# A change to a kernel

A Trainium2 kernel in raw Bass. Each change is traced through the code before it is run; then its result is given, and at the end why.

## The inputs

From the reference program:

~~~python
D_MODEL = 1024
BATCH = 1
SEQ = 512
DEPTH = 2
N_A_LAYERS = DEPTH // 2
N_B_LAYERS = DEPTH - N_A_LAYERS
EPS = 1e-6
A_HEADS = 8
A_DK = 128
A_DV = 256
A_QK_W = A_HEADS * A_DK
A_V_W = A_HEADS * A_DV
A_CONV_CH = 2 * A_QK_W + A_V_W
A_IN_W = A_CONV_CH + A_V_W + 2 * A_HEADS
CONV_W = 4
CHUNK = 64
B_Q_HEADS = 32
B_KV_HEADS = 4
B_GROUP = B_Q_HEADS // B_KV_HEADS
B_HD = 64
B_W = B_Q_HEADS * B_HD
B_KV_W = B_KV_HEADS * B_HD
WINDOW = 128
BLOCK = 128
N_BUCKETS = 32
MAX_DIST = 128
N_MIXERS = 2
POOL_WINDOWS = (2, 4, 8, 16)
N_POOL_GROUPS = len(POOL_WINDOWS)
POOL_GROUP_DIM = D_MODEL // N_POOL_GROUPS
CONV_KERNEL = 31
D_FF = ((8 * D_MODEL // 3 + 255) // 256) * 256
RMS_EPS = 1e-6
LN_EPS = 1e-5
FFN_RESIDUAL_WEIGHT = 0.5
N_POOL_LAYERS = len(range(0, DEPTH, N_MIXERS))
N_CONV_LAYERS = len(range(1, DEPTH, N_MIXERS))
_drawn_inputs = setup_inputs
def setup_inputs(seed=0):
    out = dict(first_inputs(seed))
    for name, value in second_inputs(seed + 1).items():
        if name != "x":
            out[name + "_2"] = value
    return out
def setup_inputs(seed=0):
    import zlib
    import numpy as np
    out = dict(_drawn_inputs(seed))
    spreads = {}
    factors = {'a_norm': 2.756,
     'a_o_gain': 4.891,
     'kv_norm': 8.0,
     'k_gain': 8.0,
     'b_norm': 8.0,
     'b_q_gain': 8.0,
     'b_sinks': 64.0,
     'pool_b_2': 200.0,
     'conv_b_pw1_2': 200.0,
     'conv_b_dw_2': 200.0,
     'conv_ln_b_2': 200.0,
     'conv_b_pw2_2': 200.0,
     'norm_g_2': 8.0,
     'ffn_w_in_2': 4.272,
     'ffn_w_out_2': 4.262,
     'pool_w_2': 2.956,
     'pool_scale_2': 32.184,
     'conv_w_pw1_2': 35.339,
     'conv_w_dw_2': 35.662,
     'conv_ln_g_2': 64.0,
     'conv_w_pw2_2': 26.998}
    for name, (base, spread) in spreads.items():
        noise = np.random.default_rng([zlib.crc32(name.encode()), seed]).standard_normal(out[name].shape)
        drawn = base * np.exp(spread * noise) if base else spread * noise
        out[name] = __import__('jax').numpy.asarray(drawn.astype(out[name].dtype))
    for name, factor in factors.items():
        out[name] = (out[name] * factor).astype(out[name].dtype)
    return out
~~~

## The kernel

This version passes the check below. Parts that the changes do not touch are left out, as marked.

~~~python
import math
from contextlib import ExitStack
import numpy as np
import concourse.bass as bass
from concourse import mybir
F32 = mybir.dt.float32
F32R = mybir.dt.float32r
ACT = mybir.ActivationFunctionType
ALU = mybir.AluOpType
P = 128
D = 1024
T = 512
# ... lines 13 to 47 left out
TILES = A_TILES + "II" + B_TILES
T_KV = len(A_TILES)
T_B = T_KV + 2
T_FF = [len(TILES)]
# ... lines 52 to 54 left out
T_FF.append(len(TILES))
TILES += FF_TILES
T_FF.append(len(TILES))
# ... lines 58 to 62 left out
T_FF.append(len(TILES))
TILES += FF_TILES
CHUNKS = {"I": 2, "O": 8, "F": 8, "P": 8}
def weight_slots():
    slots, last = [], 1
    for t in range(len(TILES)):
        first = next((x for x in T_FF if x <= t < x + len(FF_ORDER)), None)
# ... lines 70 to 79 left out
        last = slots[-1]
# ... lines 81 to 84 left out
CHUNK_CREDIT, SPLIT_CREDIT, IN_CREDIT, OUT_CREDIT = 1, 2, 4, 8
def chunks_before(t):
    return sum(CHUNKS[k] for k in TILES[:t])
def in_before(t):
    return 2 * TILES[:t].count("I") + 8 * TILES[:t].count("F")
# ... lines 90 to 108 left out
    def wait(self, eng, name, i=0):
        eng.wait_ge(self.sem, i * self.n + (self.n + self.pos[name] + 1))
    def before(self, eng, name, i=0):
# ... lines 112 to 135 left out
def build(nc, x, a_norm, a_w_in, a_conv, a_A_log, a_dt_bias, a_o_gain, a_w_out, kv_norm, w_kv,
# ... lines 137 to 140 left out
    with ctx:
# ... lines 142 to 279 left out
        in_free = sem("in_free")
# ... lines 281 to 323 left out
        def round_tile(act, t, i=None, period=0):
            act.wait_ge(raw_loaded[t % 2], at(lambda u: 16 * (u // 2 + 1), t, i, period))
            if t >= 2 or i is not None:
                act.wait_ge(chunk_done, at(lambda u: chunks_before(u - 1) + CHUNK_CREDIT, t, i, period))
            nc.scalar.activation(w_hi[:, weight_slot(t)], w_raw[:, t % 2], ACT.Copy).then_inc(hi_done, 1)
        def split_tile(dve, t, i=None, period=0):
            dve.wait_ge(hi_done, at(lambda u: u + 1, t, i, period))
            nc.vector.tensor_tensor(w_lo[:, weight_slot(t)], w_raw[:, t % 2], w_hi[:, weight_slot(t)].bitcast(F32),
                                    ALU.subtract).then_inc(lo_done, 1)
        def arriving(pe, h_from, wh, wl, banks, read=None, behind={}):
            for k in range(KC):
                pe.wait_ge(h_ready, h_from + k + 1)
                for c in range(2):
# ... lines 337 to 342 left out
                    elif c == 1 and read is not None:
# ... lines 344 to 353 left out
        def pe_tile(pe, t, i=None, period=0, h_from=None, all_free=False, between=None, read=None, behind={}):
# ... lines 355 to 357 left out
            if kind == "I":
                bank = 2 * ((in_before(t) // 2) % 2)
                pe.wait_ge(in_free, at(in_before, t, i, period) + (IN_CREDIT if all_free else IN_CREDIT - 2))
# ... lines 361 to 398 left out
        def in_all_free(eng, t, i=None, period=0):
            eng.wait_ge(in_free, at(in_before, t, i, period) + IN_CREDIT)
# ... lines 401 to 491 left out
        def act_h(act, q, after={}):
# ... lines 493 to 497 left out
        def act_gained(act, m, q, t, gain, last=None, before_last=None):
            for n in range(KC):
# ... lines 500 to 503 left out
                if n == KC - 1 and last is not None and m != POOL_STAT:
                    round_tile(act, last)
# ... lines 506 to 660 left out
            gates_dve.done("be", v.tensor_tensor(g["beta_exp"][:], g["beta_exp"][:], g["beta"][:], ALU.mult))
# ... lines 662 to 665 left out
        def pe_filler(pe, tiles, i=None, period=0, h_from=None):
            def parts():
                for u in tiles:
                    pe.wait_ge(lo_done, at(lambda w: w + 1 + SPLIT_CREDIT, u, i, period))
                    wh, wl = w_hi[:, weight_slot(u)], w_lo[:, weight_slot(u)]
                    if h_from is not None and u == tiles[0]:
                        pe.wait_ge(in_free, in_before(u) + IN_CREDIT - 2)
# ... lines 673 to 676 left out
                    if TILES[u] == "F":
                        pe.wait_ge(pair_ready, pairs_before(u) + 1)
                        buf = pairs_before(u) % 2
                        for n in range(8):
                            pe.wait_ge(in_free, in_before(u) + (n - 1 + IN_CREDIT))
# ... lines 682 to 690 left out
                    for c in range(2):
                        pe.wait_ge(in_free, at(in_before, u, i, period) + (c - 1 + IN_CREDIT))
# ... lines 693 to 850 left out
        def act_take_q(act, c, i):
# ... lines 852 to 858 left out
            elif not isinstance(i, int):
                n_dve.before(act, f"cv{c + 6}{TAPS - 1}", i)
            nc.scalar.activation(conv_in[:, c % 2, TAPS - 1:], ps[:, c % 2], ACT.Copy).then_inc(in_free, 1)
# ... lines 862 to 864 left out
        def act_a_first(act):
            n_act.begin(act, n_act.n)
            round_tile(act, 1)
            for c in (0, 1):
                act_take_q(act, c, -1)
            round_tile(act, 2)
# ... lines 871 to 873 left out
            round_tile(act, 3)
# ... lines 875 to 879 left out
            round_tile(act, 4)
# ... lines 881 to 884 left out
        def act_a(act, i):
            fn = nc.scalar.activation
            last, held = last_pair(i), held_pair(i)
            def take_z(c):
                t, r, period = a_tile_at(c // 2, i)
                wait_chunk(act, t, c % 2, r, period)
                fn(z_gate[:, c], ps[:, c % 2], ACT.Silu).then_inc(in_free, 1)
# ... lines 892 to 894 left out
            def rounded(k):
                if last:
                    k = {1: None, 2: 2, 3: 3, 4: None, 5: 4, 6: 5, 7: None}[k]
                    if k is not None:
                        round_tile(act, T_KV - 6 + k)
                elif held and k >= 6:
                    if k == 6:
                        round_tile(act, *a_tile_at(0, i + 1))
                else:
                    round_tile(act, *a_tile_at(k, i))
# ... lines 905 to 955 left out
            for c in range(TC):
# ... lines 957 to 963 left out
                elif c == 2:
# ... lines 965 to 997 left out
            if last:
                round_tile(act, T_KV)
            else:
                round_tile(act, *a_tile_at(1 if held else 0, i + 1))
# ... lines 1002 to 1007 left out
        def dve_tap(dve, c, j, i, n=None):
            v = nc.vector
            if j == 0:
# ... lines 1011 to 1014 left out
                dve.wait_ge(in_free, at(in_before, t, r, period) + (2 + IN_CREDIT))
# ... lines 1016 to 1028 left out
        def dve_a_first(dve):
# ... lines 1030 to 1033 left out
            split_tile(dve, 1)
            dve.wait_ge(conv_pad, 1)
            convolved(0)
            split_tile(dve, 2)
            dve_gates(dve)
            convolved(2)
            split_tile(dve, 3)
# ... lines 1041 to 1043 left out
            split_tile(dve, 4)
            convolved(6)
        def dve_a(dve, i):
# ... lines 1047 to 1052 left out
            def split(k):
                if last:
                    k = {1: None, 2: 2, 3: 3, 4: None, 5: 4, 6: 5, 7: None}[k]
                    if k is not None:
                        split_tile(dve, T_KV - 6 + k)
                elif held and k >= 6:
                    if k == 6:
                        split_tile(dve, *a_tile_at(0, i + 1))
                else:
                    split_tile(dve, *a_tile_at(k, i))
            def held_adds(n):
                if last and n >= 0:
                    t = T_KV - 4 + n // 8
                    wait_chunk(dve, t, n % 8)
                    dve.wait_ge(in_free, in_before(t) + n % 8 + IN_CREDIT)
                    v.tensor_tensor(xT[:, n % 8], xT[:, n % 8], ps[:, n % 2], ALU.add).then_inc(in_free, 1)
# ... lines 1069 to 1111 left out
            for l in lv:
# ... lines 1113 to 1116 left out
                elif l == 2:
# ... lines 1118 to 1125 left out
                elif l == 2 and not last:
# ... lines 1127 to 1166 left out
            for a in heads:
                t, r, period = a_tile_at(a, i)
                for d in range(2):
                    dve.wait_ge(in_free, at(in_before, t, r, period) + (d + 1 + IN_CREDIT))
# ... lines 1171 to 1193 left out
            if held:
                split_tile(dve, *a_tile_at(1, i + 1))
# ... lines 1196 to 1202 left out
            if last:
                add_chunks(dve, t, range(4, 8), r, period)
                split_tile(dve, T_KV)
# ... lines 1206 to 1216 left out
            split_tile(dve, 4 + NA, i, NA)
            add_chunks(dve, t + 1, range(4, 8), r, period)
        NB = 2 * len("IIO")
# ... lines 1220 to 1285 left out
        def act_kv(act):
            fn = nc.scalar.activation
            round_tile(act, T_B)
            for c in range(2):
                act.wait_ge(in_free, in_before(T_KV) + c + 1 + IN_CREDIT)
# ... lines 1291 to 1295 left out
            round_tile(act, T_B + 1)
# ... lines 1297 to 1302 left out
            round_tile(act, T_B + 2)
# ... lines 1304 to 1315 left out
        def dve_kv(dve):
# ... lines 1317 to 1321 left out
            split_tile(dve, T_KV + 1)
            dve_widen(dve, 1)
            dve_copied(dve, 1)
            def taken(c):
                wait_chunk(dve, T_KV + c // 2, c % 2)
                v.tensor_tensor(kvf[:, c], ps[:, c], n_rstd[:], ALU.mult).then_inc(in_free, 1)
            taken(0)
            taken(1)
            split_tile(dve, T_B)
# ... lines 1331 to 1338 left out
            split_tile(dve, T_B + 1)
# ... lines 1340 to 1353 left out
            split_tile(dve, T_B + 2)
# ... lines 1355 to 1360 left out
        def b_out_tile(j, pp):
            return (T_B + 4 + 3 * pp, j) if pp == 0 or not last_step(j, pp) else (T_FF[0] - 1, None)
        def last_step(j, pp):
            return isinstance(j, int) and 2 * j + pp == B_STEPS - 1
        def held_step(j, pp):
            return isinstance(j, int) and 2 * j + pp == B_STEPS - 2
        T_HELD = T_FF[0] - 2
        def pe_q_squares(pe, j, pp, bank=2):
# ... lines 1369 to 1373 left out
        def pe_b(pe, j, pp):
# ... lines 1375 to 1377 left out
            fill = pe_filler(pe, (T_HELD,)) if last else pe_filler(pe, (T_B + 2 + 3 * pp, T_B + 3 + 3 * pp), j, NB)
# ... lines 1379 to 1393 left out
            def turn(b):
# ... lines 1395 to 1399 left out
                else:
                    if last:
                        out_all_free(pe, T_FF[0] - 1)
                    elif pp == 0:
                        out_all_free(pe, T_B + 2, j, NB)
                    else:
                        out_all_free(pe, T_B + 2 + 3, j, NB)
# ... lines 1407 to 1417 left out
                        lo = B_HD * odd
                        ins = mm(ps[lo:lo + B_HD, 6 + b // 2, (b % 2) * 256:(b % 2) * 256 + 256], v_cur[:, b - half],
                                 probs_T[:, b % 2, half, odd::2, :], start=half == 0, stop=half == n - 1)
                m(f"pv{b}", ins)
            scores(0)
            fill(2 if last else 4)
            scores(1)
            fill(4)
            turn(0)
            scores(2)
            fill(3 if last else 4)
            values(0)
            turn(1)
            scores(3)
            fill(4)
            values(1)
            turn(2)
            fill(3)
            values(2)
            if last:
                in_all_free(pe, T_FF[0])
                pe_warm(2, 0)
            fill(2)
            turn(3)
            if not last:
                pe_q_squares(pe, j, pp)
            fill(3)
            if last:
                pe_warm(1, 0)
            values(3)
            if last:
                pe_warm(2, 0)
            else:
                fill(8)
                fill(0)
            t, i = b_out_tile(j, pp)
            if not held_step(j, pp):
                pe_tile(pe, t, i, NB)
        def act_q_take(act, c, t, i, j, pp):
            wait_chunk(act, t, c, i, NB)
            q_act.done(f"sq{c}{pp}", nc.scalar.activation(q_sq[:, c], ps[:, c], ACT.Square))
            nc.scalar.activation(q_cur[:, 1 - pp, c], ps[:, c], ACT.Copy).then_inc(in_free, 1)
        def act_z_take(act, c, t, i, pp):
            wait_chunk(act, t, c, i, NB)
            nc.scalar.activation(zb_gate[:, 1 - pp, c], ps[:, c], ACT.Silu).then_inc(in_free, 1)
        def act_q_hi(act, j, pp):
            b_pe.wait(act, f"S3{pp}", j)
            for c in range(2):
                q_act.wait(act, f"sq{c}{pp}", j)
                q_act.done(f"hi{c}{pp}", nc.scalar.activation(q_hi[:, pp, c], q_sq[:, c], ACT.Copy))
        def act_q_root(act, j, pp, bank=2, meanwhile=None):
            for c in range(2):
                q_pe.wait(act, f"ss{c}{pp}", j)
                q_act.done(f"ln{c}{pp}", nc.scalar.activation(q_sq[:, c], ps[:, bank + c], ACT.Ln, bias=eps[:, 0:1], scale=1.0 / B_HD))
            if meanwhile is not None:
                meanwhile()
            for c in range(2):
                q_act.wait(act, f"ln{c}{pp}", j)
                q_act.done(f"rq{c}{pp}", nc.scalar.activation(q_sq[:, c], q_sq[:, c], ACT.Exp, scale=-0.5))
        def act_group(act, j):
            if not isinstance(j, int) or j:
                b_pe.wait(act, "pv31", j - 1)
            b_act.done("kc1", nc.scalar.activation(
                k_cur[:], k_rev[:, bass.ds(j, 1), :].rearrange("p o t -> p (o t)"), ACT.Copy))
            b_act.done("vc1", nc.scalar.activation(
                v_cur[:], v_rev[:, :, bass.ds(j, 1), :].rearrange("p q o d -> p q (o d)"), ACT.Copy))
        def act_b(act, j, pp):
            fn = nc.scalar.activation
            t = T_B + 2 + 3 * pp
            last = last_step(j, pp)
            m = lambda name, ins: b_act.done(f"{name}{pp}", ins)
            def exps(b):
                b_dve.wait(act, f"neg{b}{pp}", j)
                for hh in range(4):
                    p = probs[:, b % 2, hh, 0:width(b)]
                    ins = fn(p, p, ACT.Exp, bias=small["neg"][:, b % 2, hh:hh + 1], accum_out=small["sum"][:, b % 2, hh:hh + 1])
                m(f"ex{b}", ins)
                b_dve.wait(act, f"sd{b}{pp}", j)
                m(f"se{b}", fn(small["sinke"][:, b % 2], small["sinkd"][:, b % 2], ACT.Exp))
            def copy(b):
# ... lines 1498 to 1504 stand in the diff
            exps(2)
            if not last:
                act_q_take(act, 0, t, j, j, pp)
            copy(1)
            exps(3)
            if not last:
                act_q_take(act, 1, t, j, j, pp)
                act_q_hi(act, j, pp)
            copy(2)
            if last:
                round_tile(act, T_FF[0])
            else:
                round_tile(act, t + 2, j, NB)
            copy(3)
            def operand():
                for c in range(2):
                    b_dve.wait(act, f"gt{c}{pp}", j)
                    fn(a_hi[:, pp, c], zb_gate[:, pp, c], ACT.Copy).then_inc(a_hi_ready, 1)
            if last:
                operand()
            else:
                act_q_root(act, j, pp, meanwhile=operand)
                act_z_take(act, 0, t + 1, j, pp)
# ... lines 1528 to 1534 stand in the diff
                q_dve.done(f"lo{c}{pp}", nc.vector.tensor_tensor(q_lo[:, c], q_sq[:, c], q_hi[:, pp, c].bitcast(F32), ALU.subtract))
        def dve_q_scale(dve, j, pp):
            for c in range(2):
                q_act.wait(dve, f"rq{c}{pp}", j)
                q = q_cur[:, 1 - pp, c]
                q_dve.done(f"nq{c}{pp}", nc.vector.scalar_tensor_tensor(q, q, col("q_gain", 0), q_sq[:, c],
                                                                        ALU.mult, ALU.mult))
        def dve_b(dve, j, pp):
            v = nc.vector
            t = T_B + 2 + 3 * pp
            last = last_step(j, pp)
            m = lambda name, ins: b_dve.done(f"{name}{pp}", ins)
            own = lambda name: b_dve.wait(dve, f"{name}{pp}", j)
            sink = sinks[:, bass.ds(j * 8 + 4 * pp, 4)]
            def tops(b):
                b_pe.wait(dve, f"S{b}{pp}", j)
                if b == 0:
                    dve.wait_ge(bias_loaded[pp], j * 16 + 16)
                w, r = width(b), {k: x[:, b % 2] for k, x in small.items()}
                m(f"sk{b}", v.tensor_scalar(r["sink"], sink, 1.0, None, ALU.mult))
                for hh in range(4):
                    o = (hh // 2) * 256
                    ins = v.tensor_tensor_reduce(
                        out=probs[:, b % 2, hh, 0:w], in0=ps[:, 2 + hh % 2, o:o + w],
                        in1=bias_cur[:, pp, hh, 0:w], scale=1.0, scalar=-3.0e38, op0=ALU.add, op1=ALU.max,
                        accum_out=r["max"][:, hh:hh + 1])
                m(f"add{b}", ins)
                own(f"add{b}")
                m(f"top{b}", v.tensor_tensor(r["top"], r["max"], r["sink"], ALU.max))
                own(f"top{b}")
                m(f"neg{b}", v.tensor_scalar(r["neg"], r["top"], -1.0, None, ALU.mult))
                m(f"sd{b}", v.tensor_tensor(r["sinkd"], r["sink"], r["top"], ALU.subtract))
            def norms(b):
                w, r = width(b), {k: x[:, b % 2] for k, x in small.items()}
                b_act.wait(dve, f"se{b}{pp}", j)
                m(f"dn{b}", v.tensor_tensor(r["den"], r["sum"], r["sinke"], ALU.add))
                own(f"dn{b}")
                m(f"ri{b}", v.reciprocal(r["inv"], r["den"]))
                own(f"ri{b}")
                p = probs[:, b % 2, :, 0:w]
                m(f"pn{b}", v.tensor_tensor(p, p, r["inv"].rearrange("p (h o) -> p h o", o=1).to_broadcast([P, 4, w]),
                                            ALU.mult))
            def copy(b):
                b_pe.wait(dve, f"pt{b}{pp}", j)
                m(f"pd{b}", v.tensor_copy(probs_T[:, b % 2, 1].rearrange("p h q -> p (h q)"), ps[:, 5]))
# ... lines 1580 to 1592 stand in the diff
            norms(1)
            held_adds(3)
            copy(1)
            tops(3)
            held_adds(4)
            norms(2)
            held_adds(5)
            copy(2)
            norms(3)
            held_adds(6, 7)
            if last:
                split_tile(dve, T_FF[0])
            else:
                dve_q_lo(dve, j, pp)
            copy(3)
            if not last:
                split_tile(dve, t + 2, j, NB)
            b_pe.wait(dve, f"pv3{pp}", j)
            for c in range(2):
                o = ps[:, 6:8].rearrange("p k (b c q) -> p c k b q", b=2, c=2)[:, c]
                z = zb_gate[:, pp, c].rearrange("p (k b q) -> p k b q", k=2, b=2)
                m(f"gt{c}", v.tensor_tensor(z, z, o, ALU.mult))
            t_out, i = b_out_tile(j, pp)
            dve_pair(dve, t_out, zb_gate[:, pp], i, NB)
            if not last:
# ... lines 1618 to 1626 stand in the diff
        f_silu, f_gated = sem("f_silu"), sem("f_gated")
        band_stored, band_loaded = sem("band_stored"), sem("band_loaded")
        MIX = (1, 5, 6, 2, 3, 7, 4)
        MIX_EARLY, MIX_LATE = (1, 2, 5), (6, 3, 7, 4)
        HS_ORDER = MIX_EARLY + MIX_LATE
        RING = 10
        MIX_TILES = 2 * (FF_STEPS - PLAIN)
        PER_FF = 7 * MIX_TILES
        mix_sum = {x: sem(f"mix_sum{x}") for x in (5, 6, 7, 3)}
        mix_hi, mix_lo, mix_done = sem("mix_hi"), sem("mix_lo"), sem("mix_done")
        mix_copied, mix_joined = sem("mix_copied"), sem("mix_joined")
        mix_silu, mix_hidden = sem("mix_silu"), sem("mix_hidden")
        pair_half = sem("pair_half")
        hs_made, hs_summed, hs_hi, hs_lo = sem("hs_made"), sem("hs_summed"), sem("hs_hi"), sem("hs_lo")
        SNAPS, JOINS, SILUS, HIDDENS = ("p1", "p5", "u2"), ("c11", "c12", "c22"), ("s0", "s22", "s21"), ("h0", "h22", "h21")
        def step_tile(f, s, u):
            return T_FF[f] + FF_ORDER.index((u, s))
        def mixed_at(s, u):
            return 2 * (s - PLAIN) + "gu".index(u)
        def mixed_before(f, s, u):
            return f * MIX_TILES + mixed_at(s, u)
        def quarters_before(f, s, u, x):
            return f * PER_FF + 7 * mixed_at(s, u) + MIX.index(x)
        def pe_order():
            order = []
            for s in range(PLAIN, FF_STEPS):
                for u in "gu":
                    order += [(s, u, 1), (s, u, 5)]
                    if u == "u":
                        order.append((s, "g", 4))
                    elif s % 2 == 0 and s > PLAIN:
                        order.append((s - 1, "u", 4))
                    order += [(s, u, x) for x in (6, 2, 3, 7)]
                    if u == "u" and s % 2 == 0:
                        order.append((s, u, 4))
            return order
        PE_ORDER = pe_order()
        assert len(PE_ORDER) == PER_FF
        def multiplied(eng, f, s, u, x):
            eng.wait_ge(mix_done, f * PER_FF + PE_ORDER.index((s, u, x)) + 1)
        def pair_chunks(f, r):
            return chunks_before(end_of(f)) - 8 * (FF_PAIRS - 1 - r)
        def pair_outs(f, r):
            return out_before(end_of(f)) - 8 * (FF_PAIRS - 1 - r)
        def corner(t, r, c):
            raw = w_raw[:, t % 2].rearrange("p (j k i n) -> p j i k n", j=2, i=2, n=P)
            return raw[:, c, r]
        def mix_weight(t, x):
            return {1: lambda: corner(t, 0, 0), 2: lambda: corner(t, 0, 1), 5: lambda: mix_s1, 6: lambda: mix_s2,
                    7: lambda: corner(t, 1, 0), 3: lambda: corner(t, 0, 1), 4: lambda: corner(t, 1, 1)}[x]()
        def mix_slot(f, s, u, x):
            k = (quarters_before(0, s, u, x)) % RING
            both = wg[:, k] if k < 7 else wu[:, k - 7]
            return [both[:, h].rearrange("p (k n) -> p k n", n=P) for h in range(2)]
        def mix_input(x):
            return mix_early[:, MIX_EARLY.index(x)] if x in MIX_EARLY else mix_late[:, MIX_LATE.index(x)]
        def bank_of(u, x):
            b = {1: 0 if u == "g" else 2, 5: 3, 2: 1}[{6: 1, 7: 1, 4: 1, 3: 5}.get(x, x)]
            return ps[:, b, 0:HT]
        def pe_mix(pe, f, s, u, *xs):
            for x in xs:
                i = mixed_before(f, s, u)
                pe.wait_ge(mix_lo, quarters_before(f, s, u, x) + 1)
                if s == PLAIN:
                    pe.wait_ge(hs_lo, 7 * f + HS_ORDER.index(x) + 1)
                if x == 1:
                    if s == PLAIN and u == "g":
                        in_all_free(pe, step_tile(f, s, u))
                    elif s > PLAIN and u == "g":
                        pe.wait_ge(mix_silu, 3 * (i // 2 - 1) + 3)
                    elif s > PLAIN:
                        pe.wait_ge(mix_hidden, 3 * (i // 2 - 1) + 3)
                elif x == 5 and mixed_at(s, u):
                    pe.wait_ge(mix_joined, 3 * (i - 1) + 2)
                elif x == 2 and mixed_at(s, u):
                    pe.wait_ge(mix_joined, 3 * (i - 1) + 1)
                elif x == 6:
                    pe.wait_ge(mix_copied, 3 * i + 1)
                elif x == 3:
                    pe.wait_ge(mix_copied, 3 * i + 2)
                elif x == 7:
                    pe.wait_ge(mix_copied, 3 * i + 3)
                elif x == 4:
# ... lines 1710 to 1717 left out
        def pe_half(pe, f, r, h, *ns):
# ... lines 1719 to 1723 left out
            for n in ns:
# ... lines 1725 to 1727 left out
                elif h == 0:
# ... lines 1729 to 1736 left out
                elif n == 7:
# ... lines 1738 to 1744 left out
        def pe_ff(pe, f, m, q):
            t = T_FF[f]
# ... lines 1747 to 1779 left out
        def ff_silu(act, f, s, c):
            act.wait_ge(in_free, in_before(step_tile(f, s, "g")) + (c + 1 + IN_CREDIT))
# ... lines 1782 to 1784 left out
        def high_half(act, f, s, d):
            if s < PLAIN:
                act.wait_ge(in_free, in_before(step_tile(f, s, "u")) + (d + 1 + IN_CREDIT))
            else:
# ... lines 1789 to 1791 left out
                elif d == 0 and s % 2:
                    act.wait_ge(pair_half, FF_PAIRS * f + (s - 1) // 2)
                elif d == 0:
# ... lines 1795 to 1805 left out
        def quarter_high(act, f, s, u, *xs):
# ... lines 1807 to 1809 left out
            for x in xs:
# ... lines 1811 to 1817 left out
                elif j >= 4:
# ... lines 1819 to 1821 left out
        def copy(act, f, s, u, name):
# ... lines 1823 to 1827 left out
            elif s > PLAIN:
# ... lines 1829 to 1843 left out
        def round_out(act, f, s):
# ... lines 1845 to 1850 left out
            elif s % 2:
# ... lines 1852 to 1896 left out
        def act_ff(act, f, m):
            t = T_FF[f]
# ... lines 1899 to 1901 left out
            round_tile(act, t + 2)
# ... lines 1903 to 1905 left out
            round_tile(act, t + 3)
# ... lines 1907 to 1909 left out
            round_tile(act, t + 4)
# ... lines 1911 to 1940 left out
        def round_after(act, f):
            act.wait_ge(pair_half, FF_PAIRS * (f + 1))
            round_tile(act, end_of(f) + 1)
# ... lines 1944 to 1951 left out
        def hs_sum(dve, f, x):
# ... lines 1953 to 1956 left out
            elif x == 5:
                dve.wait_ge(hs_summed, 4 * f + 1)
                out, a, b = hs_a[:, :, right], hs_a[:, :, right], hs_a[:, :, left]
            elif x == 6:
# ... lines 1961 to 1971 left out
        def ff_scale(dve, f, s, c):
            t = step_tile(f, s, "g")
            wait_chunk(dve, t, c)
            nc.vector.tensor_tensor(f_gate[:, c], ps[:, c], n_rstd[:], ALU.mult).then_inc(in_free, 1)
# ... lines 1976 to 1978 left out
        def ff_product(dve, f, s, c):
# ... lines 1980 to 1983 left out
            nc.vector.tensor_tensor(f_hid[:, c], f_gate[:, c], ps[:, 2 + c], ALU.mult).then_inc(in_free, 1)
# ... lines 1985 to 2006 left out
        def quarter_sum(dve, f, s, u, *xs):
# ... lines 2008 to 2010 left out
            for x in xs:
# ... lines 2012 to 2015 left out
                elif x == 6:
# ... lines 2017 to 2021 left out
                elif x == 7:
# ... lines 2023 to 2043 left out
        def hidden(dve, f, s, name):
# ... lines 2045 to 2049 left out
            elif name == "h22":
# ... lines 2051 to 2131 left out
        def dve_ff(dve, f, m, gain, ending):
            t = T_FF[f]
            split_tile(dve, t + 1)
            dve_widen(dve, m)
            split_tile(dve, t + 2)
# ... lines 2137 to 2147 left out
            split_tile(dve, t + 3)
# ... lines 2149 to 2154 left out
            split_tile(dve, t + 4)
# ... lines 2156 to 2222 left out
            dve.sem_inc(in_free, 2 * MIX_TILES)
            ending(end_of(f))
        def dve_ff_next(dve, q, gain):
            def ending(end):
                def add(n):
                    if n == 5:
                        split_tile(dve, end + 1)
# ... lines 2230 to 2321 left out
        def act_pool(act, q):
            act_root(act, POOL_STAT, bank=4)
            for g in range(4):
                act_pool_out(act, g)
                if g == 2:
                    round_tile(act, T_POOL + 1)
        def dve_pool(dve, q, gain):
# ... lines 2329 to 2336 left out
            def add(n):
# ... lines 2338 to 2341 left out
                if n == 1:
                    split_tile(dve, T_POOL + 1)
# ... lines 2344 to 2372 left out
        def pe_conv(pe, m, q):
# ... lines 2374 to 2376 left out
            with pe.Fori(0, KC // 2 - 1) as i:
                t = T_PW1 + NC
                pe_tile(pe, t, i, NC, between=lambda: pe.wait_ge(in_free, at(in_before, t, i, NC) + IN_CREDIT))
# ... lines 2380 to 2383 left out
            for n in range(KC):
# ... lines 2385 to 2388 left out
                elif n == KC - 2:
# ... lines 2390 to 2451 left out
        def act_glu(act, base, i=None):
            t = T_PW1 + base
            if i is not None:
                round_tile(act, t + 1, i, NC)
            round_tile(act, t + 2, i, NC)
# ... lines 2457 to 2461 left out
        def act_conv(act, m):
# ... lines 2463 to 2466 left out
            for n in range(KC):
# ... lines 2468 to 2470 left out
                elif n < 2:
# ... lines 2472 to 2488 left out
            round_tile(act, T_PW2 + 1)
# ... lines 2490 to 2494 left out
            for s in (2, 3):
# ... lines 2496 to 2498 left out
                round_tile(act, T_PW2 + s)
            round_tile(act, T_PW2 + 4)
        def dve_glu(dve, base, i=None):
            v, t = nc.vector, T_PW1 + base
            for c in range(2):
# ... lines 2504 to 2510 left out
                v.tensor_tensor(own, ps[:, c:c + 1, :], rstd, ALU.mult).then_inc(in_free, 2)
                dve.wait_ge(glu_act, n + 1 if i is None else i * 2 + (n + 1))
                dve.wait_ge(in_free, at(in_before, t, i, NC) + (2 * c + 2 + IN_CREDIT))
# ... lines 2514 to 2531 left out
        def dve_conv(dve, m):
# ... lines 2533 to 2536 left out
            split_tile(dve, T_PW1 + 1)
            dve_widen(dve, m - 1)
            split_tile(dve, T_PW1 + 2)
# ... lines 2540 to 2542 left out
            for i in range(KC // 2):
                t = T_PW1 + NC + 2 * i
                if i < KC // 2 - 1:
                    split_tile(dve, t + 1)
# ... lines 2547 to 2553 left out
                if i < KC // 2 - 1:
                    split_tile(dve, t + 2)
# ... lines 2556 to 2575 left out
            split_tile(dve, T_PW2 + 1)
# ... lines 2577 to 2582 left out
            for s in range(3):
                add_chunks(dve, T_PW2 + s, range(4 if s == 0 else 2, 8))
                if s < 2:
                    add_chunks(dve, T_PW2 + s + 1, range(0, 2))
                    dve_pair(dve, T_PW2 + s + 2, dw_y[:, 2 * s + 4:2 * s + 6])
                    split_tile(dve, T_PW2 + s + 2)
            split_tile(dve, T_FF[3])
# ... lines 2590 to 2756 left out
        def pe_first_tile(pe):
            wh, wl = w_hi[:, weight_slot(0)], w_lo[:, weight_slot(0)]
            pe.wait_ge(cols_ready, 1)
            for k in range(KC):
# ... lines 2761 to 2763 left out
                elif k == KC // 2:
# ... lines 2765 to 2772 left out
        def act_setup(act):
            act.sem_inc(in_free, IN_CREDIT)
# ... lines 2775 to 2870 left out
        def act_last(act, m, t):
            nc.scalar.activation(table_junk[:], eps[:, 0:1], ACT.Sqrt).then_inc(junk_ready, 1)
            for n in range(KC):
# ... lines 2874 to 2876 left out
                elif n == 1:
# ... lines 2878 to 2921 left out
        T_A_END, T_B_END = T_KV, T_FF[0]
        def added(t):
            return lambda e, n: out_added(e, t, n)
        def end_of(f):
            return T_FF[f] + 2 + 3 * (FF_STEPS - 1)
# ... lines 2927 to 2930 left out
        def _(sp):
# ... lines 2932 to 2953 left out
            def b_step(j, pp):
                t = T_B + 2 + 3 * pp
                for k, c in enumerate((0, B_W)):
                    load(sp, t + k, cols256(b_w_in[0], bass.ds(j * 512 + (256 * (pp + 1) + c), 256)), j, NB)
                load(sp, t + 2, rows256(b_w_out[0], bass.ds(j * 512 + 256 * pp, 256)), j, NB)
# ... lines 2959 to 2962 left out
            load(sp, T_FF[0] - 1, rows256(b_w_out[0], slice(B_W - 256, B_W)))
            def ff(f):
                t, (l, k) = T_FF[f], FF_W[f]
# ... lines 2966 to 3027 left out
        def _(act):
# ... lines 3029 to 3037 left out
            round_tile(act, T_KV + 1)
# ... lines 3039 to 3046 left out
            act_gained(act, 2, 3, T_B_END - 1, gain_of("norm_g", 0), last=T_FF[0] + 1)
# ... lines 3048 to 3050 left out
            act_gained(act, 4, 5, T_POOL, gain_of("norm_g", 2 * KC), last=T_FF[1] + 1)
            act_ff(act, 1, 4)
            act_gained(act, 5, 6, end_of(1), gain_of("norm_g", 3 * KC), last=T_FF[2] + 1, before_last=lambda: round_after(act, 1))
# ... lines 3054 to 3058 left out
            act_gained(act, 8, 8, T_PW2 + 3, gain_of("norm_g", 5 * KC), last=T_FF[3] + 1)
# ... lines 3060 to 3134 left out
~~~

## The check

Each version is built for the chip and then run in the instruction-level simulator with its race detector on. The run must end, and the outputs must be finite and agree with the reference within bounds. A version can fail by a data race, a semaphore race, a deadlock, NaN or inf, wrong values, a read of memory that it has not written, or a refusal by the build. The simulator fills memory that was never written with NaN and refuses most reads of bytes that still belong to an earlier tile.

## Change 1, to the kernel above

~~~diff
--- before.py
+++ after.py
@@ -1498,7 +1498,9 @@
                 b_pe.wait(act, f"pt{b}{pp}", j)
                 m(f"pc{b}", fn(probs_T[:, b % 2, 0].rearrange("p h q -> p (h q)"), ps[:, 4], ACT.Copy))
             exps(0)
-            if not last:
+            if last:
+                round_tile(act, T_FF[0] - 1)
+            else:
                 round_tile(act, t + 1, j, NB)
             exps(1)
             copy(0)
@@ -1528,7 +1530,8 @@
                 if pp == 1:
                     act_group(act, j + 1)
                 act_z_take(act, 1, t + 1, j, pp)
-                round_tile(act, t + 3, j, NB)
+                if not held_step(j, pp):
+                    round_tile(act, t + 3, j, NB)
         def dve_q_lo(dve, j, pp):
             for c in range(2):
                 q_act.wait(dve, f"hi{c}{pp}", j)
@@ -1580,13 +1583,16 @@
             def held_adds(*ns):
                 for n in ns if last else ():
                     wait_chunk(dve, T_HELD, n)
+                    dve.wait_ge(in_free, in_before(T_HELD) + n + IN_CREDIT)
                     v.tensor_tensor(xT[:, n], xT[:, n], ps[:, n % 2], ALU.add).then_inc(in_free, 1)
             tops(0)
             held_adds(0)
             norms(0)
             tops(1)
             held_adds(1)
-            if not last:
+            if last:
+                split_tile(dve, T_FF[0] - 1)
+            else:
                 split_tile(dve, t + 1, j, NB)
             tops(2)
             held_adds(2)
@@ -1618,9 +1624,7 @@
                 dve_q_scale(dve, j, pp)
             if last:
                 dve_gained(dve, 3, gain_of("norm_g", 0), lambda n: add_chunks(dve, t_out, (n,), i, NB))
-            elif held_step(j, pp):
-                split_tile(dve, t + 3, j, NB)
-            else:
+            elif not held_step(j, pp):
                 add_chunks(dve, t_out, range(0, 2), i, NB)
                 split_tile(dve, t + 3, j, NB)
                 add_chunks(dve, t_out, range(2, 8), i, NB)
~~~

### Trace

1. Hunks in order.
- `act_b`, after `exps(0)`: the last step now calls `round_tile(act, T_FF[0] - 1)`. It touches `w_hi`, `w_raw`, `hi_done`, `raw_loaded`, `chunk_done`.
- `act_b`, end: `round_tile(act, t + 3, j, NB)` is skipped in the held step.
- `held_adds`: adds `dve.wait_ge(in_free, in_before(T_HELD) + n + IN_CREDIT)`. It touches semaphore `in_free` and guards `ps[:, 0:2]`.
- `dve_b`, after `held_adds(1)`: the last step now calls `split_tile(dve, T_FF[0] - 1)`. It touches `w_lo`, `w_hi`, `w_raw`, `hi_done`, `lo_done`.
- `dve_b`, end: the held step no longer splits `t + 3`.

2. Is the moved tile the same tile? `B_W // 256` gives 8 steps, so the held step is number 6 (j=3, pp=0) and the last is 7 (j=3, pp=1). NB is 6. For the held step t = T_B+2, displaced by 18 to T_B+20. There t and t+1 are the next q and z (T_B+20, T_B+21), t+2 is its out tile (T_B+22), and t+3 is T_B+23. `b_out_tile` gives the held step T_B+4 displaced by 18, also T_B+22, and `T_HELD = T_FF[0] - 2`. With T_FF[0] = T_B+24, the old `t + 3` equals `T_FF[0] - 1`. Each side drops one call and gains one for that tile, so `hi_done` and `lo_done` totals are unchanged.

3. Is tile order kept on both queues? ACT rounds T_B+22 in the held step after `copy(2)`, T_B+23 in the last step after `exps(0)`, and T_B+24 after that step's `copy(2)`. DVE splits T_B+22 after the held step's `copy(3)`, T_B+23 after `held_adds(1)`, and T_B+24 before `copy(3)`. The sequences are the same and monotone. `hi_done >= u + 1` therefore names the right tile each time. For steps 0 to 5 `held_step` is false and both calls remain, so a middle trip such as j=1, pp=0 still rounds and splits t+3.

4. Can the new round block ACT forever? It waits for `raw_loaded[t % 2]` and `chunks_before(T_FF[0] - 2) + CHUNK_CREDIT`, which is every chunk through T_B+21. That is the z tile, and the held step's `act_z_take(act, 1, t + 1, j, pp)` has already waited for its second chunk. No chunk from the last step is required. The weight load is `load(sp, T_FF[0] - 1, ...)`. Its guard is left out, but the raw buffer it reuses belongs to T_B+21, whose split precedes PE's work on that tile. Nothing in the last step's compute has to happen first, so the printed code shows no cycle here.

5. Can the new split block DVE? It follows `tops(0)`, `norms(0)`, `tops(1)` and `held_adds(1)`. ACT needs `neg0` and `sd0` from `tops(0)` to finish `exps(0)`, then rounds. DVE reaches `tops(1)` without needing `exps(1)`, and the split needs only `hi_done` from ACT after `exps(0)`. ACT's next need is `neg1`, produced by `tops(1)` before the split. No cycle closes.

6. Does PE need the tile earlier than its new preparation? In the last step `fill` uses `(T_HELD,)`, waiting for `lo_done` at T_HELD+1+SPLIT_CREDIT. That is met by the held step's `split_tile(dve, t + 2, j, NB)`. T_FF[0]-1 is consumed by the closing `pe_tile(pe, t, i, NB)`, after `values(3)`. DVE's split comes well before its `pv3` wait, so the data can be ready without waiting on that `pe_tile`. A later load into the same raw buffer (T_FF[0]+1) should wait for this split; the `load` body is left out, but the count it would use is unchanged.

7. Are slot contents safe? Rounding T_B+23 later than before, under the same `chunk_done` wait, cannot overwrite an older reader sooner. `w_lo` is written only after `hi_done`, which followed that wait. The `weight_slots` body is partly left out but unchanged.

8. Does the new `in_free` wait have the right count? T_HELD adds release `in_free` eight times, matching the 8 that `in_before` gives an "F" tile, and `pe_filler`'s F branch uses `in_before(u) + (n - 1 + IN_CREDIT)`. Writing B for `in_before(T_HELD)`, after the held step's q and z takes the semaphore is B+4.
- n=0: wait B+4, met by ACT's z chunk 1.
- n=1: wait B+5, met by DVE's add 0.
- n=7: wait B+11, met by add 6.

PE chunk n waits B+n+3: chunk 0 at B+3, chunk 1 at B+4, chunk 2 at B+5, which is add 0. No wait exceeds what precedes it, and the last step has no q or z take to disturb the count. So no hang.

9. Did removing the held-step split lose an order? The old split waited for `hi_done`, raised by a round queued after both z takes, so DVE was ordered after ACT's last `in_free` increment. Without it, could add 0 raise `in_free` to B+4 before ACT's z chunk 1, letting PE chunk 1 overwrite bank 1 early? PE chunk 0 needs only B+3, so the hazard would be real. The added wait closes it: add 0 is held until B+4, which only ACT's second z take can supply.

10. Do other last-step DVE accesses need the lost order?
- `gt` updates `zb_gate[:, 1]`, which ACT's held-step z take wrote. The `in_free` wait and the moved split's `hi_done` both come first.
- `tops(0)` rewrites `small` and `probs` half 0. The held step's `norms(2)` waited for `se2` and `copy(2)` for `pt2`, covering ACT's and PE's use of that half.
- `tops(0)` reads banks 2 and 3 only after `S0`; ACT's root reads of those banks belong to PE's ordering before it writes scores, and no line of that changes.
- The adds on `xT` follow earlier DVE adds with many own-semaphore waits (`own("add0")` and on) between. The Trainium skill says a DVE same-engine read-after-write needs a wait or an intervening operation, and both are present.

11. Are operands legal? The moved ACT copy and DVE subtract use the same SBUF views as before the change. No allocation, shape or engine changes.

12. Weighing: the riskiest point is `in_free` shared by ACT's z takes and DVE's held adds once the old split is gone. The new line `dve.wait_ge(in_free, in_before(T_HELD) + n + IN_CREDIT)` closes it. The remaining doubt lies in left-out loader and PE lines. The forecast is a pass.

Verdict before the run: it passes the check (chance of passing: 88 in 100).

### Result

The version passed the check.

## Why change 1 passed

A near version failed with a semaphore race:

~~~text
SemaphoreRace: DVE (I-7335) increments semaphore 105:in_free from 104 to 105 and is not ordered after PE (I-16690)'s wait for it >= 104, which can be met by Activation (I-2228) (incremented it to 104) and also by this update: on hardware the wait may pass after either.
~~~

From that version to this one:

~~~diff
--- before.py
+++ after.py
@@ -1584,4 +1584,5 @@
                 for n in ns if last else ():
                     wait_chunk(dve, T_HELD, n)
+                    dve.wait_ge(in_free, in_before(T_HELD) + n + IN_CREDIT)
                     v.tensor_tensor(xT[:, n], xT[:, n], ps[:, n % 2], ALU.add).then_inc(in_free, 1)
             tops(0)
~~~

The weak place is `in_free` in the last step, raised both by ACT's z takes in the held step and by `held_adds`. Write B for `in_before(T_HELD)`. Once every earlier take is done the count is B+4. PE's filler waits `in_before(u) + (n - 1 + IN_CREDIT)`, so chunk 0 needs B+3 and chunk 1 needs B+4. Chunk 0 can therefore run before ACT's second z take has emptied `ps[:, 1]`, and DVE could add it that early if nothing else held the add.

Before the change, the held step's `split_tile(dve, t + 3, j, NB)` waited on `hi_done` from a round queued after that z take. The change moves the split to after `held_adds(1)`, so add 0 loses that order. The line `dve.wait_ge(in_free, in_before(T_HELD) + n + IN_CREDIT)` restores it: add 0 waits for B+4, which only the second z take can supply.

The near version lacks exactly this line. With B = 100, its message fits: PE waits for 104 (likely chunk 1), Activation supplies 104, and DVE's update to 105 (likely add 0) is not ordered after that wait and could supply 104 itself. The deciding rule, that one wait must not be meetable by two unordered increments, comes from the message. No chip run is shown (not run).

The trace in hindsight. Step 9 decided it: it found the order lost with the held-step split and named the new wait that replaces it. 

Step 8's recount holds: add n waits B+n+4, chunk n waits B+n+3. The eight `held_adds` releases are printed; that `in_before` counts eight for `T_HELD`, as for an "F" tile, rests on the left-out `B_TILES`. Step 2's eight steps and T_FF[0] = T_B+24 agree with the printed indices, though `B_STEPS` is left out. Steps 4 and 6 rest on the left-out `load` body, step 5 on the left-out filler parts, and step 7 on `weight_slots`. The pass settles those doubts for the simulator only. The near version's message confirms step 9's hazard.

To carry over. When a split is moved later in a queue, check which increments of a shared semaphore its wait had ordered behind another engine's. Here add 0 needed its own `in_free` wait, at the count that only ACT's second z take supplies.
